# A change to a kernel

A Trainium2 kernel in raw Bass. Each change is traced through the code before it is run; then its result is given, and at the end why.

## The inputs

From the reference program:

~~~python
D_MODEL = 1024
BATCH = 1
SEQ = 128
DEPTH = 1
DEC_BATCH = 1
DEC_SEQ = 1024
PAST_LEN = 256
GRID_W = 64
N_RET_HEADS = 4
RET_DK = 256
RET_DV = 256
D_RET = N_RET_HEADS * RET_DV
D_QK = N_RET_HEADS * RET_DK
D_CONV = 1024
CONV_WIDTH = 31
D_FF = 2816
FFN_CONV_WIDTH = 3
CHUNK = 128
ROPE_BASE = 10000.0
EPS = 1e-6
GN_EPS = 1e-5
IN_COLS = 2 * D_QK + 2 * D_RET + 2 * D_CONV + 2 * D_MODEL
kernel_name = 'retention_conformer_convffn_dit_step'
_drawn_inputs = setup_inputs
def setup_inputs(seed: int = 0) -> dict:
    key = jax.random.key(seed)
    ks = jax.random.split(key, 32)
    def nrm(k, shape, scale):
        return jax.random.normal(k, shape, jnp.float32) * scale
    gamma = 1.0 - 2.0 ** (-5.0 - np.arange(N_RET_HEADS))
    base_logit = jnp.asarray(np.log(gamma) - np.log1p(-gamma), dtype=jnp.float32)
    st_shape = (DEC_BATCH, DEPTH, N_RET_HEADS, RET_DK, RET_DV)
    return {
        'x_prompt': nrm(ks[0], (BATCH, SEQ, D_MODEL), 1.0),
        'x_sample': nrm(ks[1], (DEC_BATCH, DEC_SEQ, D_MODEL), 1.0),
        'state_ret_fwd': nrm(ks[2], st_shape, 0.5),
        'state_ret_bwd': nrm(ks[3], st_shape, 0.5),
        'c': nrm(ks[4], (DEC_BATCH, D_MODEL), 1.0),
        'c_ctx': nrm(ks[5], (D_MODEL,), 1.0),
        'norm1_pre': 1.0 + nrm(ks[6], (DEPTH, D_MODEL), 0.1),
        'norm1_post': 1.0 + nrm(ks[7], (DEPTH, D_MODEL), 0.1),
        'norm2_pre': 1.0 + nrm(ks[8], (DEPTH, D_MODEL), 0.1),
        'norm2_post': 1.0 + nrm(ks[9], (DEPTH, D_MODEL), 0.1),
        'ada_w': nrm(ks[10], (DEPTH, D_MODEL, 6 * D_MODEL), D_MODEL ** -0.5),
        'ada_b': nrm(ks[11], (DEPTH, 6 * D_MODEL), 0.02),
        'w_in': nrm(ks[12], (DEPTH, D_MODEL, IN_COLS), D_MODEL ** -0.5),
        'ret_decay_fwd': base_logit[None] + nrm(ks[13], (DEPTH, N_RET_HEADS), 0.1),
        'ret_decay_bwd': base_logit[None] + nrm(ks[14], (DEPTH, N_RET_HEADS), 0.1),
        'ret_gn_w': 1.0 + nrm(ks[15], (DEPTH, D_RET), 0.1),
        'ret_w_out': nrm(ks[16], (DEPTH, D_RET, D_MODEL), D_RET ** -0.5),
        'conv_dw_w': nrm(ks[17], (DEPTH, CONV_WIDTH, D_CONV), CONV_WIDTH ** -0.5),
        'conv_dw_b': nrm(ks[18], (DEPTH, D_CONV), 0.02),
        'conv_ln_w': 1.0 + nrm(ks[19], (DEPTH, D_CONV), 0.1),
        'conv_ln_b': nrm(ks[20], (DEPTH, D_CONV), 0.02),
        'conv_w_out': nrm(ks[21], (DEPTH, D_CONV, D_MODEL), D_CONV ** -0.5),
        'w_mix_out': nrm(ks[22], (DEPTH, D_MODEL, D_MODEL), D_MODEL ** -0.5),
        'ffn_w_up': nrm(ks[23], (DEPTH, D_MODEL, 2 * D_FF), D_MODEL ** -0.5),
        'ffn_dw_w': nrm(ks[24], (DEPTH, FFN_CONV_WIDTH, 2 * D_FF), FFN_CONV_WIDTH ** -0.5),
        'ffn_dw_b': nrm(ks[25], (DEPTH, 2 * D_FF), 0.02),
        'ffn_w_down': nrm(ks[26], (DEPTH, D_FF, D_MODEL), D_FF ** -0.5),
    }
def setup_inputs(seed=0):
    import zlib
    import numpy as np
    out = dict(_drawn_inputs(seed))
    spreads = {}
    factors = {'state_ret_fwd': 27.526,
     'state_ret_bwd': 31.468,
     'conv_dw_b': 6.225,
     'conv_ln_b': 8.0,
     'ffn_dw_b': 5.188}
    for name, (base, spread) in spreads.items():
        noise = np.random.default_rng([zlib.crc32(name.encode()), seed]).standard_normal(out[name].shape)
        drawn = base * np.exp(spread * noise) if base else spread * noise
        out[name] = __import__('jax').numpy.asarray(drawn.astype(out[name].dtype))
    for name, factor in factors.items():
        out[name] = (out[name] * factor).astype(out[name].dtype)
    return out
~~~

## The kernel

This version passes the check below. Parts that the changes do not touch are left out, as marked.

~~~python
from contextlib import ExitStack
import numpy as np
import concourse.bass as bass
from concourse import mybir
P = 128
D = 1024
KT = D // P
LAT, CTX = 1024, 128
T = LAT + CTX
NT = T // P
NL = LAT // P
TG = 384
NTG = T // TG
TL = 192
NTL = T // TL
HEADS, DK, DV = 4, 256, 256
# ... lines 17 to 19 left out
FKT = FF // P
EPS, GN_EPS = 1e-6, 1e-5
GRID_W = 64
CHW = 1024
# ... lines 24 to 31 left out
AX = mybir.AxisListType
V_C, V_CC, V_N1PRE, V_N2PRE, V_LNW, V_LNB, V_CDB, V_N1POST, V_N2POST, V_ADAB = 0, 8, 16, 24, 32, 40, 48, 56, 64, 72
SH1, SC1, G1, SH2, SC2, G2 = range(6)
def shape_tables():
    nf = DK // 4
    inv = (10000.0 ** (-np.arange(nf, dtype=np.float32) / nf)).astype(np.float32)
    tok = np.arange(LAT)
# ... lines 39 to 47 left out
    scale = DK ** -0.5
    dist = np.stack([np.maximum(rel, 0), np.maximum(-rel, 0), (rel >= 0) * scale, (rel <= 0) * scale], 1)
    table = np.concatenate([pos, dist.reshape(P, 4 * P)], 1).astype(np.float32)
    return rope.reshape(NL, P, 4 * P), np.ascontiguousarray(table)
def build(nc, a, out_xp, out_xs, out_sf, out_sb):
    ctx = ExitStack()
    def sb(name, shape, dt=F32, stack=None):
        return (stack or ctx).enter_context(nc.sbuf_tensor(name, shape, dt))
    def sem(name):
        return ctx.enter_context(nc.semaphore(name))
    with ctx:
# ... lines 59 to 65 stand in the diff
        gain_d = nc.dram_tensor("gain_d", [64, P], F32, kind="Internal").ap()
        w_base = (nc.sbuf_base + 31) // 32 * 32
        W_hi = sb("W_hi", [P, 6, CHW], F32R)
        W_lo = sb("W_lo", [P, 6, CHW], F32R)
        W_raw = sb("W_raw", [P, 3, CHW])
        V0 = sb("V0", [P, P])
        VF = sb("VF", [P, 4 * FKT * 2])
        mod = sb("mod", [P, 48, 2])
        ident = sb("ident", [P, P])
        mean_w = sb("mean_w", [P, P])
        mst = sb("mst", [P, NT, 8])
        arena = (nc.sbuf_base + 31) // 32 * 32
        def at(name, shape, off, dt=F32):
            return nc.alloc_sbuf_tensor_at(name, shape, dt, offset=off)
# ... lines 80 to 105 left out
        gates = sb("gates", [P, 2, T], F32, s_U)
# ... lines 107 to 109 left out
        s_Q = ExitStack()
        gn_row = sb("gn_row", [P, D], F32, s_Q)
        gn_head = sb("gn_head", [P, 256], F32, s_Q)
        qk_st = sb("qk_st", [P, 3, 512], F32, s_Q)
        vg_st = sb("vg_st", [P, 3, 512], F32, s_Q)
        rope_c = sb("rope_c", [P, 512], F32, s_Q)
        rope_s = sb("rope_s", [P, 512], F32, s_Q)
        sb("rope_gap", [P, 2 * U_IN + 2 * T + 2 * U_OUT + 64 - (D + 256 + 6 * 512 + 2 * 512)], F32, s_Q)
# ... lines 118 to 127 stand in the diff
        qkvg = sb("qkvg", [P, NT, 4, 256], F32, s_R)
        S = sb("S", [P, NL, 2, 512], F32, s_R)
# ... lines 130 to 161 left out
        mask = sb("mask", [P, P], F32, s_R)
        mtmp = sb("mtmp", [P, 4, P], F32, s_R)
# ... lines 164 to 205 stand in the diff
            return (W_hi[:, s, :], W_lo[:, s, :]) if s < 6 else (W2_hi[:, s - 6, :], W2_lo[:, s - 6, :])
        def wraw(n, ring):
            s = n % ring
            return W_raw[:, s, :] if s < 3 else W2_raw[:, 0, :]
        def mslot(n):
# ... lines 211 to 214 left out
            return X_hi[:, n - 18, :], X_lo[:, n - 18, :]
# ... lines 216 to 228 left out
        q.dve_own = sem("dve_own")
# ... lines 230 to 240 left out
        q.ada_used = sem("ada_used")
# ... lines 242 to 258 left out
        q.adaU_ok = sem("adaU_ok")
# ... lines 260 to 308 left out
        q.rT_ok = sem("rT_ok")
        q.rT_s0 = sem("rT_s0")
# ... lines 311 to 319 stand in the diff
        q.mt_ev = sem("mt_ev")
        q.m_hi_ok = sem("m_hi_ok")
# ... lines 322 to 354 left out
        conv_st = [q.conv_st0, q.conv_st1]
        gate_st = [q.gate_st0, q.gate_st1]
# ... lines 357 to 360 left out
        cr_in = [sem(f"cr_in{g}") for g in range(NTG)]
# ... lines 362 to 379 left out
        def f_loads(i, role):
            if isinstance(i, int):
                return f_number(i, role) // 3 + 1
# ... lines 383 to 392 stand in the diff
        def T_number(j):
            return j + 1 if j < 2 else 2 * j + 1
# ... lines 395 to 402 left out
        def up_bank(kind, g):
            return (0, 1, 4)[g] if kind == 0 else (2, 3, 5)[g]
        block = ctx.enter_context(nc.Block())
        @block.sync
        def _(sp):
# ... lines 408 to 443 left out
            def q_chunk(h, e):
                g, j = e // 4, e % 4
                sp.wait_ge(q.w_lo, h * 8 + (32 + e - 3))
# ... lines 447 to 475 stand in the diff
                return gain_d[c * KT:(c + 1) * KT, :].rearrange("k p -> (k p)").partition_broadcast(P)
            wr, wc, wx = (a[n][0].rearrange("(k p) n -> p k n", p=P) for n in ("ret_w_out", "conv_w_out", "w_mix_out"))
            def m_chunk(n):
                if n == 0:
                    sp.wait_ge(q.w_lo, 64)
                if n >= 3:
# ... lines 482 to 488 stand in the diff
                    sp.dma_start(dst.rearrange("p (k n) -> p k n", k=2),
                                 wx[:, 2 * j:2 * j + 2, half * 512:(half + 1) * 512]).then_inc(wr_in[n % 3], 16)
# ... lines 491 to 498 left out
            def state_loads(h, first):
                for d, (name, slot) in enumerate((("state_ret_fwd", 0), ("state_ret_bwd", NL - 1))):
# ... lines 501 to 506 left out
            for s_ in qk_st_s + vg_st_s:
                sp.wait_ge(s_, 16 * 3)
# ... lines 509 to 513 left out
            for s_ in qk_st_s + vg_st_s:
                sp.wait_ge(s_, 16 * 3 * HEADS)
# ... lines 516 to 524 left out
            for s_, n in ((rT_s[0], 5), (rT_s[1], 4)):
# ... lines 526 to 547 stand in the diff
                if n < 8:
                    sp.dma_start(part_d[n], part_t[:, n % 2, :]).then_inc(part_st[n % 2], 16)
# ... lines 550 to 556 left out
            def xt_load(t):
# ... lines 558 to 560 left out
                sp.dma_start(xt[:, t % 2, :], x_of(t)).then_inc(xt_in[t % 2], 16)
# ... lines 562 to 571 left out
            def f_chunk(i, role):
# ... lines 573 to 577 left out
                else:
                    p, kind = role // 4, role % 2
                    sp.dma_start(dst.rearrange("p (k n) -> p k n", k=KT),
                                 wu[:, :, bass.ds(i * 256 + (p * P + kind * FF), P)]).then_inc(wr_in[f_raw(i, role)], 16)
# ... lines 582 to 591 left out
            for s_, n in ((xt_st[0], 5), (xt_st[1], 4)):
                sp.wait_ge(s_, 16 * n)
# ... lines 594 to 617 left out
        def _(pe):
            def mm(out, l, r, start, stop):
                return pe.matmul(out, l, r, start=start, stop=stop)
# ... lines 621 to 663 left out
            def u_step(i, e):
# ... lines 665 to 674 left out
                if e == 0 and not isinstance(i, int):
                    pe.wait_ge(q.adaU_ok, i)
# ... lines 677 to 684 left out
            def q_step(h, first):
                for n in range(18):
# ... lines 687 to 693 left out
                    for k in range(KT):
# ... lines 695 to 699 left out
                        mm(o, A_hi[:, t, k, :], wh, k == 0, False)
# ... lines 701 to 716 stand in the diff
            for h in range(1, HEADS):
# ... lines 718 to 727 left out
            def r_head(h, first):
# ... lines 729 to 779 left out
                for j in range(NT):
# ... lines 781 to 807 left out
                    mm(o, sm_hi[:, p, :], v_hi[:, p, :], True, False)
                    mm(o, sm_hi[:, p, :], v_lo[:, p, :], False, False)
                    mm(o, sm_lo[:, p, :], v_hi[:, p, :], False, True).then_inc(q.in_ps, 1)
# ... lines 811 to 814 left out
                turned(HEADS - 1, j)
# ... lines 816 to 830 stand in the diff
                        mm(o, wh[:, k, :], hi[:, k, tok], k == 0, False)
# ... lines 832 to 837 stand in the diff
                pe.wait_ge(q.t_dve, 5 * t + XN2)
# ... lines 839 to 841 left out
                for k in range(KT):
                    last = pe.transpose(ps[:, b0 + k // 4, (k % 4) * P:(k % 4 + 1) * P], mo[:, t % 2, k * P:(k + 1) * P], ident[:, :])
                last.then_inc(q.h2_ps, 1)
            for t in range(NT):
                for half in range(2):
# ... lines 847 to 849 left out
                    for k in range(KT):
# ... lines 851 to 853 left out
                        if half == 0 and t % 3 == 0:
                            pe.wait_ge(q.m_lo_ok, NTG * k + t // 3 + 1)
# ... lines 856 to 862 left out
            def up(i, p, kind, groups=range(NTG), first=False):
# ... lines 864 to 866 left out
                if not first:
                    pe.wait_ge((q.fa_ev, q.fg_ev)[kind], i * 2 + p)
# ... lines 869 to 872 left out
                if NTG - 1 in groups:
                    last.then_inc((q.fa_ps, q.fg_ps)[kind], 1)
            def down(i, first=False):
# ... lines 876 to 878 left out
                for n in range(2 * NT):
# ... lines 880 to 883 left out
                    tok, col = slice(t * P, (t + 1) * P), slice(half * 512, (half + 1) * 512)
# ... lines 885 to 916 left out
        def _(act):
            def copy(dst, src):
                return act.activation(dst, src, ACT.Copy)
# ... lines 920 to 935 left out
            for k in range(KT):
# ... lines 937 to 941 left out
                act.activation(h_[:, 0:LAT].rearrange("p (b n) -> p b n", b=2), ps[:, b:b + 2, :], ACT.Identity,
                               bias=mod[:, SH1 * KT + k, 0:1], scale=hscale[:, k, 0:1])
                act.activation(h_[:, LAT:T], ps[:, b + 2, 0:P], ACT.Identity,
                               bias=mod[:, SH1 * KT + k, 1:2], scale=hscale[:, k, 1:2]).then_inc(q.hT_f, 1)
# ... lines 946 to 997 left out
            act.wait_ge(q.ada_used, 48)
            for s_ in gate_st:
                act.wait_ge(s_, 16 * KT)
# ... lines 1001 to 1008 left out
            for s_ in conv_st:
                act.wait_ge(s_, 16 * KT)
# ... lines 1011 to 1015 left out
            def q_step(h, first, last):
# ... lines 1017 to 1028 left out
                for t in range(NT):
# ... lines 1030 to 1034 left out
                    src = ps[:, (9 + t) % 6, :]
                    copy(vg_st[:, t % 3, 0:256], src[:, 0:256])
# ... lines 1037 to 1062 stand in the diff
            act.wait_ge(q.dk_arg, 7)
            act.activation(dk_c[:, :, :], dk_a[:, :, :], ACT.Exp).then_inc(q.dk_exp, 1)
            act.wait_ge(q.gain_t, 1)
            copy(gmr[:, :], ps[0:64, 7, 0:P]).then_inc(q.gain_c, 1)
            for h in range(1, HEADS):
                q_step(h, False, h == HEADS - 1)
            def split_m(n):
                if n < 3:
                    act.wait_ge(q.q_ps, 18 * HEADS)
                elif n < 16:
                    act.wait_ge(q.mt_ps, NTG * (n - 2))
                else:
                    act.wait_ge(q.mt_ps, NTG * (14 if n == 16 else 15 if n == 17 else 16))
                act.wait_ge(wr_in[n % 3], 16 * (n // 3 + 1))
                copy(mslot(n)[0], wraw(n, 3)).then_inc(q.w_hi, 1)
            def r_head(h, first):
                for c in range(NT):
# ... lines 1080 to 1083 left out
                    copy(k_hi[:, s, :], qkvg[:, c, 1, :]).then_inc(q.kv_hi, 1)
                    act.wait_ge(q.vs_ok, h * NT + c + 1)
                    copy(vs_hi[:, s, :], vs[:, s, :]).then_inc(q.kv_hi, 1)
# ... lines 1087 to 1092 left out
                    if c == 6:
# ... lines 1094 to 1096 left out
                        for d in range(2):
                            ins = act.activation(mtmp[:, d, :], tab[:, NPOS + d * P:NPOS + (d + 1) * P], ACT.Exp,
                                                 scale=hd[:, 6 + d:7 + d])
                        ins.then_inc(q.mexp, 1)
                state_evac(h, NL - 1, first)
                if first:
                    for s_ in qk_st_s + vg_st_s:
                        act.wait_ge(s_, 16 * 3 * HEADS)
# ... lines 1105 to 1150 left out
            def state_evac(h, c, first):
# ... lines 1152 to 1161 left out
                else:
                    if not first:
                        act.wait_ge(q.st_f_st, h * 32)
                    copy(st_out[:, :, :, :], ps[:, b:b + 2, :].rearrange("p d (k e) -> p d k e", k=2)).then_inc(q.P_evac, 1)
# ... lines 1166 to 1169 left out
            def norm_root(h, j):
                p = j % 2
                act.wait_ge(q.gn_v, h * NT + (j + 1))
                act.activation(gstd[:, p, 1:2], gstd[:, p, 0:1], ACT.Sqrt).then_inc(q.gn_q, 1)
            def rT_out(h, j, first):
# ... lines 1175 to 1179 left out
                copy(rT_st[:, p, :, :].rearrange("p k n -> p (k n)"), ps[:, turned_bank(j), 0:256]).then_inc(q.rT_ok, 1)
# ... lines 1181 to 1196 left out
            def hi_part(g, raw, hi, which):
                act.wait_ge(cr_in[g], 16 * (which + 1))
                tok = slice(g * TG, (g + 1) * TG)
                for k in range(KT):
                    copy(hi[:, k, tok], raw[:, k, tok]).then_inc(q.cr_hi_ok, 1)
            def m_part(e):
                n, g = e // NTG - 8, e % NTG
                act.wait_ge(q.mt_ev, e + 1)
                t = slice(3 * g, 3 * g + 3)
                copy(m_hi[:, t, n, :], m_raw[:, t, n, :]).then_inc(q.m_hi_ok, 1)
            def split_f(i, role, used=None):
                if used is not None:
                    act.wait_ge(*used)
# ... lines 1210 to 1217 stand in the diff
                elif n == 14:
# ... lines 1219 to 1229 stand in the diff
                act.wait_ge(q.mo_ps, 2 * t + 2)
                if t:
                    act.wait_ge(q.t_act, 4 * (t - 1) + SQ_2)
                b0, b1 = mix_banks(t)
                act.activation(sq_junk[:, :].rearrange("p (b n) -> p b n", b=2), ps[:, b0:b1, :], ACT.Square,
                               accum_out=mst[:, t, 0:1]).then_inc(q.t_act, 1)
            def square_2(t):
                act.wait_ge(q.t_dve, 5 * t + X2)
                act.dma_start(x2_d[t], xt[:, t % 2, :]).then_inc(xt_st[t % 2], 16)
                act.wait_ge(q.t_act, 4 * t + SQ_1)
                act.activation(sq_junk[:, :], xt[:, t % 2, :], ACT.Square, accum_out=mst[:, t, 4:5]).then_inc(q.t_act, 1)
            def root(t, which):
                act.wait_ge(q.t_dve, 5 * t + (VAR_1, VAR_2)[which])
                c = 4 * which
                act.activation(mst[:, t, c + 2:c + 3], mst[:, t, c + 1:c + 2], ACT.Sqrt).then_inc(q.t_act, 1)
            def B_part(t):
                act.wait_ge(q.h2_ps, t + 1)
                b0, b1 = turn_banks(t)
                copy(B_hi[:, t, :, :].rearrange("p (b k) n -> p b (k n)", b=2), ps[:, b0:b1, :]).then_inc(q.B_hi_ok, 1)
            act.wait_ge(q.mt_ev, 16 * NTG)
# ... lines 1250 to 1263 left out
            def f_step(i, p, first=False):
                for kind in range(2):
                    ev, c0, cv = ((q.fa_ev, q.fa_c0, q.fa_c), (q.fg_ev, q.fg_c0, q.fg_c))[kind]
                    act.wait_ge((q.fa_ps, q.fg_ps)[kind], i * 2 + p + 1)
# ... lines 1268 to 1272 left out
                    copy(f_in[:, kind, 2 + LAT:2 + T], ps[:, b2, LAT - 2 * TG:TG]).then_inc(ev, 1)
                    act.wait_ge(ev, i * 2 + p + 1)
                    if not first:
                        act.wait_ge((q.gact_lo, q.fprod)[kind], i * 2 + p)
                    act.activation(f_cv[:, kind, :], f_in[:, kind, 1:1 + F_OUT], ACT.Identity,
                                   bias=VF[:, bass.ds(i * 2 + (6 * FKT + kind * FKT + p), 1)],
                                   scale=VF[:, bass.ds(i * 2 + (2 * FKT + kind * FKT + p), 1)]).then_inc(c0, 1)
# ... lines 1280 to 1472 left out
        def _(dve):
            steps = [0]
            def then(ins):
                steps[0] += 1
                ins.then_inc(q.dve_own, 1)
                dve.wait_ge(q.dve_own, steps[0])
# ... lines 1479 to 1541 left out
            def q_step(h, first):
                for t in range(NT):
# ... lines 1544 to 1548 left out
                    if t < NL:
# ... lines 1550 to 1555 left out
                        for a_ in range(2):
                            for s_ in range(2):
                                ins = dve.tensor_tensor(parts(rope_s[:, :])[:, s_, :, a_, :], parts(src)[:, s_, :, 1 - a_, :],
# ... lines 1559 to 1563 left out
                        dve.tensor_tensor(dst, rope_c[:, :], rope_s[:, :], ALU.add).then_inc(q.rope_ok, 1)
# ... lines 1565 to 1581 left out
            for m in (13, 11, 9, 7, 5, 3):
                then(dve.scalar_tensor_tensor(out=p_, in0=p_, scalar=1.0 / m, in1=zz, op0=ALU.add, op1=ALU.mult))
            then(dve.scalar_tensor_tensor(out=p_, in0=p_, scalar=1.0, in1=z_, op0=ALU.add, op1=ALU.mult))
            then(dve.tensor_scalar(p_, p_, 2.0, None, ALU.mult))
            then(dve.scalar_tensor_tensor(out=lg[:, :], in0=dec[:, :], scalar=0.0, in1=p_, op0=ALU.min, op1=ALU.subtract))
# ... lines 1587 to 1592 left out
            dve.wait_ge(q.dk_exp, 2)
# ... lines 1594 to 1621 stand in the diff
                if c == 0:
# ... lines 1623 to 1628 left out
                dve.scalar_tensor_tensor(out=S[:, c + 1, :, 0:256], in0=S[:, c, :, 0:256], scalar=hd[:, 4:5],
                                         in1=ps[:, 2 * (c % 2), :].rearrange("p (k e) -> p k e", k=2), op0=ALU.mult, op1=ALU.add).then_inc(q.Sscan, 1)
            def finish(h, j, first=False):
                p = j % 2
                dve.wait_ge(q.gn_q, h * NT + (j + 1))
                dve.reciprocal(gstd[:, p, 2:3], gstd[:, p, 1:2]).then_inc(q.gn_r, 1)
# ... lines 1635 to 1637 left out
                dve.tensor_scalar(o_y[:, p, :], o_o[:, p, :], bn2[:, p, 0:1], gstd[:, p, 2:3], ALU.subtract, ALU.mult).then_inc(q.y_ok, 1)
            def r_head(h, first):
# ... lines 1640 to 1643 left out
                for c in range(NT):
# ... lines 1645 to 1654 left out
                    if c == 8:
                        dve.wait_ge(q.mexp, h + 1)
                        for d in range(2):
                            ins = dve.tensor_tensor(mtmp[:, 2 + d, :], mtmp[:, d, :], tab[:, NPOS + (2 + d) * P:NPOS + (3 + d) * P], ALU.mult)
                        ins.then_inc(q.mask_ok, 1)
                        dve.wait_ge(q.mask_ok, h * 2 + 1)
                        dve.tensor_tensor(mask[:, :], mtmp[:, 2, :], mtmp[:, 3, :], ALU.add).then_inc(q.mask_ok, 1)
                if first:
                    for s_ in qk_st_s + vg_st_s:
                        dve.wait_ge(s_, 16 * 3 * HEADS)
                def T_part(j):
                    p = j % 2
                    dve.wait_ge(q.Tv_hi, h * 2 * NT + T_number(j))
                    dve.tensor_tensor(T_lo[:, p, :], ps[:, 4 + p, :], Fv(T_hi[:, p, :]), ALU.subtract).then_inc(q.T_lo_ok, 1)
# ... lines 1669 to 1680 left out
                def bwd(c):
                    dve.wait_ge(q.Sscan, h * 14 + (13 - c))
                    dve.scalar_tensor_tensor(out=S[:, c, :, 256:512], in0=S[:, c + 1, :, 256:512], scalar=hd[:, 5:6],
                                             in1=S[:, c, :, 256:512], op0=ALU.mult, op1=ALU.add).then_inc(q.Sscan, 1)
# ... lines 1685 to 1696 left out
                for j in range(NT):
# ... lines 1698 to 1701 left out
                    if j >= 1:
                        dve.wait_ge(q.oa_ok, h * NL + j)
                        dve.scalar_tensor_tensor(out=o_b[:, p, :], in0=ps[:, p, 256:512], scalar=hd[:, 1:2],
                                                 in1=o_a[:, p, :], op0=ALU.mult, op1=ALU.add).then_inc(q.ob_ok, 1)
# ... lines 1706 to 1711 left out
                    if j >= 1:
                        dve.wait_ge(q.ob_ok, h * NL + j)
                        dve.tensor_tensor(o_o[:, p, :], o_, o_b[:, p, :], ALU.add).then_inc(q.o_ok, 1)
# ... lines 1715 to 1722 left out
                    dve.tensor_scalar(gstd[:, p, 0:1], bn2[:, p, 1:2], GN_EPS, None, ALU.add).then_inc(q.gn_v, 1)
# ... lines 1724 to 1728 left out
            def lo_part(g, raw, hi, lo, which):
                tok = slice(g * TG, (g + 1) * TG)
# ... lines 1731 to 1737 stand in the diff
                    if g == 0:
                        dve.wait_ge(gate_in[n % 2], 16 * (n // 2 + 1))
# ... lines 1740 to 1752 stand in the diff
                    t = slice(3 * g, 3 * g + 3)
                    if g == 0:
# ... lines 1755 to 1773 stand in the diff
                dve.wait_ge(q.t_act, 4 * t + (SQ_1, SQ_2)[which])
                dve.tensor_scalar(mst[:, t, c + 1:c + 2], mst[:, t, c:c + 1], 1.0 / D, EPS, ALU.mult, ALU.add).then_inc(q.t_dve, 1)
            def residual(t):
                p = t % 2
                dve.wait_ge(q.t_act, 4 * t + ROOT_1)
                then(dve.reciprocal(mst[:, t, 3:4], mst[:, t, 2:3]))
# ... lines 1780 to 1788 left out
                dve.tensor_tensor(xt[:, p, :], xt[:, p, :], mo[:, p, :], ALU.add).then_inc(q.t_dve, 1)
            def second_norm(t):
# ... lines 1791 to 1795 left out
                dve.tensor_tensor(mo[:, p, :], mo[:, p, :], sh2_row[:, :], ALU.add).then_inc(q.t_dve, 1)
            def B_lo_part(t):
# ... lines 1798 to 1800 left out
                dve.tensor_tensor(flat(B_lo[:, t, :, :]), ps[:, b0:b1, :], Fv(flat(B_hi[:, t, :, :])), ALU.subtract).then_inc(q.B_lo_ok, 1)
# ... lines 1802 to 1880 left out
~~~

## The check

Each version is built for the chip and then run in the instruction-level simulator with its race detector on. The run must end, and the outputs must be finite and agree with the reference within bounds. A version can fail by a data race, a semaphore race, a deadlock, NaN or inf, wrong values, a read of memory that it has not written, or a refusal by the build. The simulator fills memory that was never written with NaN and refuses most reads of bytes that still belong to an earlier tile. The race detector takes semaphore waits and drains, with what follows from them, as order. Queue order serves between TensorE's matmuls and transposes, except in the row-tile case below; on another engine it does not order a compute instruction's write after an earlier compute instruction's read, whatever the distance. It also counts as data races, when nothing orders them, two engines on one PSUM bank and 32-partition quadrant, reads included; two matmuls from different row tiles of one tiling mode into one bank and quadrant; and two Pool instructions in which different Q7 cores both read or both write the same 16 partitions, the cores being counted from each operand's start partition. A wait on an engine's compute instruction covers its earlier compute instructions. Most reads of SBUF or PSUM bytes last written under another tensor's name are refused, padding included.

## Change 1, to the kernel above

~~~diff
--- before.py
+++ after.py
@@ -59,7 +59,6 @@
         conv_d = nc.dram_tensor("conv_d", [KT, P, T], F32, kind="Internal").ap()
         gate_d = nc.dram_tensor("gate_d", [2, KT, P, T], F32, kind="Internal").ap()
         qkvg_d = nc.dram_tensor("qkvg_d", [HEADS, NT, P, 1024], F32, kind="Internal").ap()
-        c_d = nc.dram_tensor("c_d", [KT, P, T], F32, kind="Internal").ap()
         part_d = nc.dram_tensor("part_d", [KT, P, T], F32, kind="Internal").ap()
         rT_d = nc.dram_tensor("rT_d", [KT, P, T], F32, kind="Internal").ap()
         x2_d = nc.dram_tensor("x2_d", [NT, P, D], F32, kind="Internal").ap()
@@ -118,10 +117,6 @@
         rope = sb("rope", [P, 3, 2, 256], F32, s_Q)
         gm1 = sb("gm1", [P, 64], F32, s_Q)
         gmr = sb("gmr", [64, P], F32, s_Q)
-        lnb = sb("lnb", [P, KT, TL], F32, s_Q)
-        ln_a = sb("ln_a", [P, TL], F32, s_Q)
-        ln_sq = sb("ln_sq", [P, 2, TL], F32, s_Q)
-        ln_acc = sb("ln_acc", [P, TL], F32, s_Q)
         s_Q.close()
         s_L.close()
         s_R = ExitStack()
@@ -164,42 +159,45 @@
         s_R.close()
         w_hi_at, w_lo_at = w_base, w_base + 6 * CHW * 4
         act_bytes = KT * T * 4
-        c_at = arena
-        r_at = arena + 2 * act_bytes
+        r_at = arena
+        c_at = arena + 2 * act_bytes
         c_hi = at("c_hi", [P, KT, T], c_at, F32R)
         c_lo = at("c_lo", [P, KT, T], c_at + act_bytes, F32R)
         c_raw = at("c_raw", [P, KT, T], c_at + act_bytes)
         r_hi = at("r_hi", [P, KT, T], r_at, F32R)
         r_lo = at("r_lo", [P, KT, T], r_at + act_bytes, F32R)
         r_raw = at("r_raw", [P, KT, T], r_at + act_bytes)
-        m_hi = at("m_hi", [P, NT, KT, P], c_at, F32R)
-        m_lo = at("m_lo", [P, NT, KT, P], c_at + act_bytes, F32R)
-        m_raw = at("m_raw", [P, NT, KT, P], c_at + act_bytes)
-        B_hi = at("B_hi", [P, NT, KT, P], c_at, F32R)
-        B_lo = at("B_lo", [P, NT, KT, P], c_at + act_bytes, F32R)
+        m_hi = at("m_hi", [P, NT, KT, P], r_at, F32R)
+        m_lo = at("m_lo", [P, NT, KT, P], r_at + act_bytes, F32R)
+        m_raw = at("m_raw", [P, NT, KT, P], r_at + act_bytes)
+        B_hi = at("B_hi", [P, NT, KT, P], r_at, F32R)
+        B_lo = at("B_lo", [P, NT, KT, P], r_at + act_bytes, F32R)
         gate_t = at("gate_t", [P, 2, T], w_hi_at + 3 * CHW * 4)
         part_t = at("part_t", [P, 2, T], w_lo_at + 3 * CHW * 4)
         sq_junk = at("sq_junk", [P, D], w_hi_at + 3 * CHW * 4)
         sh2_row = at("sh2_row", [P, D], w_lo_at + 3 * CHW * 4)
-        X_hi = at("X_hi", [P, 6, CHW], r_at, F32R)
-        X_lo = at("X_lo", [P, 6, CHW], r_at + 6 * CHW * 4, F32R)
-        mo = at("mo", [P, 2, D], r_at + 12 * CHW * 4)
-        xt = at("xt", [P, 2, D], r_at + 14 * CHW * 4)
-        g1_row = at("g1_row", [P, D], r_at + 16 * CHW * 4)
-        s2_row = at("s2_row", [P, D], r_at + 17 * CHW * 4)
-        y_acc = at("y_acc", [P, NT, D], r_at)
+        X_hi = at("X_hi", [P, 6, CHW], c_at, F32R)
+        X_lo = at("X_lo", [P, 6, CHW], c_at + 6 * CHW * 4, F32R)
+        mo = at("mo", [P, 2, D], c_at + 12 * CHW * 4)
+        xt = at("xt", [P, 2, D], c_at + 14 * CHW * 4)
+        g1_row = at("g1_row", [P, D], c_at + 16 * CHW * 4)
+        s2_row = at("s2_row", [P, D], c_at + 17 * CHW * 4)
+        y_acc = at("y_acc", [P, NT, D], c_at)
         up32 = lambda x: (x + 31) // 32 * 32
-        f_at = r_at + NT * D * 4
+        f_at = c_at + NT * D * 4
         fc_at = f_at + up32(2 * F_IN * 4)
         g_at = fc_at + up32(2 * F_OUT * 4)
         f_in = at("f_in", [P, 2, F_IN], f_at)
         f_cv = at("f_cv", [P, 2, F_OUT], fc_at)
         g_hi = at("g_hi", [P, 2, T], g_at, F32R)
         g_lo = at("g_lo", [P, 2, T], g_at + 2 * T * 4, F32R)
-        x2t = at("x2t", [P, NT, D], c_at)
-        g2_row = at("g2_row", [P, 2, D], c_at + NT * D * 4)
-        ej = at("ej", [P, D], c_at + (NT + 2) * D * 4)
-        est = at("est", [P, NT, 4], c_at + (NT + 3) * D * 4)
+        c_sq = at("c_sq", [P, KT, T], c_at)
+        ln_a = at("ln_a", [P, 2, TG], w_hi_at + 3 * CHW * 4 + 2 * T * 4)
+        ln_v = at("ln_v", [P, 2, TG], w_lo_at + 3 * CHW * 4 + 2 * T * 4)
+        x2t = at("x2t", [P, NT, D], r_at)
+        g2_row = at("g2_row", [P, 2, D], r_at + NT * D * 4)
+        ej = at("ej", [P, D], r_at + (NT + 2) * D * 4)
+        est = at("est", [P, NT, 4], r_at + (NT + 3) * D * 4)
         ps = ctx.enter_context(nc.psum_tensor("ps", [P, 8, 512], F32))
         def wslot(n, ring):
             s = n % ring
@@ -311,9 +309,8 @@
         q.rT_s1 = sem("rT_s1")
         q.ln_dve = sem("ln_dve")
         q.ln_act = sem("ln_act")
+        q.ln_own = sem("ln_own")
         q.ln_pe = sem("ln_pe")
-        q.ln_in = sem("ln_in")
-        q.c_st = sem("c_st")
         q.cr_hi_ok = sem("cr_hi_ok")
         q.cr_lo_ok = sem("cr_lo_ok")
         q.mt_ps = sem("mt_ps")
@@ -383,10 +380,17 @@
             return i * 2 + (1 + (role + 4 if role in (2, 3) else role - 2) // 3)
         SQ_1, ROOT_1, SQ_2, ROOT_2 = 1, 2, 3, 4
         VAR_1, MO, X2, VAR_2, XN2 = 1, 2, 3, 4, 5
-        LN_D, LN_A = KT + 4, 2 * KT + 1
-        LN_SUM, LN_CENTRED, LN_ACC, LN_VAR, LN_SCALED = 1, 2, 2, KT + 3, KT + 4
-        LN_PE = {8: (0, 0), 11: (1, 0), 13: (0, 1), 16: (1, 1)}
-        LN_AT = {9: (0, 0), 10: (1, 0), 12: (2, 0), 14: (0, 1), 15: (1, 1), 17: (2, 1)}
+        LN_MEAN, LN_VAR = {2: 0, 5: 1, 8: 2}, {6: 0, 9: 1, 13: 2}
+        LN_PE_MEAN, LN_PE_VAR = (1, 2, 4), (3, 5, 6)
+        LN_DVE = {0: [("sum", 0)], 3: [("centre", 0), ("sum", 1)], 5: [("squares", 0)], 6: [("centre", 1), ("eps", 0), ("sum", 2)],
+                  8: [("scale", 0), ("squares", 1)], 9: [("centre", 2), ("eps", 1)], 11: [("scale", 1), ("squares", 2)],
+                  13: [("split", 0), ("eps", 2)], 15: [("scale", 2)], 17: [("split", 1)], 20: [("split", 2)]}
+        LN_ACT = {4: [("square", 0)], 6: [("square", 1), ("root", 0)], 8: [("silu", 0)], 9: [("square", 2), ("root", 1)],
+                  11: [("silu", 1)], 13: [("root", 2)], 15: [("silu", 2)]}
+        ln_done = {}
+        for plan in (LN_DVE, LN_ACT):
+            made = [x for e in sorted(plan) for x in plan[e] if x[0] not in ("split", "silu")]
+            ln_done.update({x: n + 1 for n, x in enumerate(made)})
         OUT = [NL] + list(range(NL))
         def turned_bank(j):
             return 2 if j < NT - 2 else 4 + (j - (NT - 2))
@@ -447,29 +451,11 @@
                 for s in range(2):
                     sp.dma_start(wraw(e, 4).rearrange("p (k s n) -> p k s n", k=2, s=2)[:, :, s, :],
                                  w_in_s[:, 2 * j:2 * j + 2, 2 * g + s, bass.ds(h * 256, 256)]).then_inc(wl_in[e % 4], 16)
-            def ln_load(l):
-                if l == 0:
-                    for s_ in conv_st:
-                        sp.wait_ge(s_, 16 * KT)
-                    sp.wait_ge(q.ada_used, 48)
-                    for s_ in gate_st:
-                        sp.wait_ge(s_, 16 * KT)
-                else:
-                    sp.wait_ge(q.c_st, 16 * l)
-                sp.dma_start(lnb[:, :, :], conv_d[:, :, l * TL:(l + 1) * TL].rearrange("k p n -> p k n")).then_inc(q.ln_in, 16)
             for e in range(8):
                 q_chunk(0, e)
-            for e in range(8):
-                q_chunk(1, e)
             for h in range(1, HEADS):
-                ln_load(2 * (h - 1))
-                if h + 1 < HEADS:
-                    for e in range(4):
-                        q_chunk(h + 1, e)
-                ln_load(2 * (h - 1) + 1)
-                if h + 1 < HEADS:
-                    for e in range(4, 8):
-                        q_chunk(h + 1, e)
+                for e in range(8):
+                    q_chunk(h, e)
             sp.wait_ge(q.gain_c, 1)
             sp.dma_start(gain_d, gmr[:, :]).then_inc(q.gain_st, 16)
             def row_of(c):
@@ -482,7 +468,7 @@
                     sp.wait_ge(q.w_lo, N_L + n - 2)
                 dst = wraw(n, 3)
                 if n < 16:
-                    w, m = (wc, n) if n < 8 else (wr, n - 8)
+                    w, m = (wr, n) if n < 8 else (wc, n - 8)
                     sp.dma_start(dst.rearrange("p (k n) -> p k n", k=KT), w[:, :, m * P:(m + 1) * P]).then_inc(wr_in[n % 3], 16)
                 else:
                     half, j = (n - 16) // 4, (n - 16) % 4
@@ -526,22 +512,20 @@
                 sp.wait_ge(s_, 16 * n * HEADS)
             sp.sem_inc(q.mem_free, 1)
             def gate_load(n):
-                w, m = (1, n) if n < 8 else (0, n - 8)
+                w, m = (0, n) if n < 8 else (1, n - 8)
                 sp.dma_start(gate_t[:, n % 2, :], gate_d[w, m]).then_inc(gate_in[n % 2], 16)
             def part_load(n):
                 sp.wait_ge(part_st[n % 2], 16 * 4)
                 sp.dma_start(part_t[:, n % 2, :], part_d[n - 8]).then_inc(part_in[n % 2], 16)
-            for s_ in [q.c_st]:
-                sp.wait_ge(s_, 16 * NTL)
             for g in range(NTG):
                 tok = slice(g * TG, (g + 1) * TG)
-                sp.dma_start(c_raw[:, :, tok], c_d[:, :, tok].rearrange("k p n -> p k n")).then_inc(cr_in[g], 16)
+                sp.dma_start(r_raw[:, :, tok], rT_d[:, :, tok].rearrange("k p n -> p k n")).then_inc(cr_in[g], 16)
             gate_load(0)
             gate_load(1)
             for g in range(NTG):
                 tok = slice(g * TG, (g + 1) * TG)
-                sp.wait_ge(q.cr_hi_ok, KT * (g + 1))
-                sp.dma_start(r_raw[:, :, tok], rT_d[:, :, tok].rearrange("k p n -> p k n")).then_inc(cr_in[g], 16)
+                sp.wait_ge(cr_in[g], 16)
+                sp.dma_start(c_raw[:, :, tok], conv_d[:, :, tok].rearrange("k p n -> p k n")).then_inc(cr_in[g], 16)
             for n in range(16):
                 m_chunk(n + 3)
                 sp.wait_ge(q.mt_ev, NTG * (n + 1))
@@ -701,16 +685,6 @@
                         mm(o, A_hi[:, t, k, :], wl, False, False)
                         last = mm(o, A_lo[:, t, k, :], wh, False, k == KT - 1)
                     last.then_inc(q.q_ps, 1)
-                    if not first and n in LN_PE:
-                        l = 2 * (h - 1) + LN_PE[n][1]
-                        (ln_mean, ln_var)[LN_PE[n][0]](l)
-            def ln_mean(l):
-                pe.wait_ge(q.ln_dve, LN_D * l + LN_SUM)
-                pe.wait_ge(q.adaU_ok, 4)
-                mm(ps[:, 6, 0:TL], mean_w[:, :], ln_a[:, :], True, True).then_inc(q.ln_pe, 1)
-            def ln_var(l):
-                pe.wait_ge(q.ln_dve, LN_D * l + LN_ACC + KT)
-                mm(ps[:, 6, 0:TL], mean_w[:, :], ln_acc[:, :], True, True).then_inc(q.ln_pe, 1)
             q_step(0, True)
             pe.wait_ge(q.mod_ok, 4)
             pe.transpose(ps[0:64, 7, 0:P], gm1[:, :], ident[:, :]).then_inc(q.gain_t, 1)
@@ -816,15 +790,15 @@
             pe.wait_ge(q.rT_ok, HEADS * NT)
             pe.wait_ge(q.o_ok, HEADS * NT)
             def tile(n):
-                hi, lo = (c_hi, c_lo) if n < 8 else (r_hi, r_lo)
+                hi, lo = (r_hi, r_lo) if n < 8 else (c_hi, c_lo)
                 pe.wait_ge(q.w_lo, N_L + n + 1)
                 wh, wl = (x.rearrange("p (k n) -> p k n", k=KT) for x in mslot(n))
                 for g in range(NTG):
                     e = NTG * n + g
-                    if e >= 2:
-                        pe.wait_ge(q.mt_ev, e - 1)
+                    if e >= 4:
+                        pe.wait_ge(q.mt_ev, e - 3)
                     tok = slice(g * TG, (g + 1) * TG)
-                    o = ps[:, e % 2, 0:TG]
+                    o = ps[:, e % 4, 0:TG]
                     for k in range(KT):
                         if n in (0, 8):
                             pe.wait_ge(q.cr_lo_ok, n // 8 * NTG * KT + g * KT + k + 1)
@@ -832,6 +806,16 @@
                         mm(o, wh[:, k, :], lo[:, k, tok], False, False)
                         last = mm(o, wl[:, k, :], hi[:, k, tok], False, k == KT - 1)
                     last.then_inc(q.mt_ps, 1)
+                    if e in LN_MEAN:
+                        ln_mean(LN_MEAN[e])
+                    if e in LN_VAR:
+                        ln_var(LN_VAR[e])
+            def ln_mean(g):
+                pe.wait_ge(q.ln_dve, ln_done["sum", g])
+                mm(ps[:, 6, 0:TG], mean_w[:, :], ln_a[:, g % 2, :], True, True).then_inc(q.ln_pe, 1)
+            def ln_var(g):
+                pe.wait_ge(q.ln_dve, ln_done["squares", g])
+                mm(ps[:, 7, 0:TG], mean_w[:, :], ln_v[:, g % 2, :], True, True).then_inc(q.ln_pe, 1)
             for n in range(16):
                 tile(n)
             def h2_turns(t):
@@ -1037,26 +1021,7 @@
                     act.activation(vg_st[:, t % 3, 256:512], src[:, 256:512], ACT.Silu).then_inc(q.vg_evac, 1)
                     if t:
                         vg_store(t - 1)
-                    if not first and 9 + t in LN_AT:
-                        step, l = LN_AT[9 + t]
-                        (ln_squares, ln_root, ln_silu)[step](2 * (h - 1) + l)
                 vg_store(NT - 1)
-            def ln_squares(l):
-                act.wait_ge(q.ln_dve, LN_D * l + LN_CENTRED)
-                for k in range(KT):
-                    if k >= 2:
-                        act.wait_ge(q.ln_dve, LN_D * l + LN_ACC + k - 1)
-                    act.activation(ln_sq[:, k % 2, :], lnb[:, k, :], ACT.Square).then_inc(q.ln_act, 1)
-            def ln_root(l):
-                act.wait_ge(q.ln_dve, LN_D * l + LN_VAR)
-                act.activation(ln_a[:, :], ln_acc[:, :], ACT.Sqrt).then_inc(q.ln_act, 1)
-            def ln_silu(l):
-                act.wait_ge(q.ln_dve, LN_D * l + LN_SCALED)
-                for k in range(KT):
-                    act.activation(lnb[:, k, :], lnb[:, k, :], ACT.Silu, bias=V0[:, V_LNB + k:V_LNB + k + 1],
-                                   scale=V0[:, V_LNW + k:V_LNW + k + 1]).then_inc(q.ln_act, 1)
-                act.wait_ge(q.ln_act, LN_A * (l + 1))
-                act.dma_start(c_d[:, :, l * TL:(l + 1) * TL].rearrange("k p n -> p k n"), lnb[:, :, :]).then_inc(q.c_st, 16)
             q_step(0, True, False)
             act.wait_ge(q.dk_arg, 1)
             act.activation(lgt[:, 1, :], lgt[:, 0, :], ACT.Exp, scale=-1.0).then_inc(q.dk_exp, 1)
@@ -1210,8 +1175,25 @@
                 slot = f_raw(i, role)
                 act.wait_ge(wr_in[slot], (f_loads(i, role) + M_CHUNKS // 3) * 16)
                 copy(W_hi[:, role, :], W_raw[:, slot, :]).then_inc(q.w_hi, 1)
+            def ln_square(g):
+                act.wait_ge(q.ln_dve, ln_done["centre", g])
+                tok = slice(g * TG, (g + 1) * TG)
+                act.activation(c_sq[:, :, tok], c_raw[:, :, tok], ACT.Square).then_inc(q.ln_act, 1)
+            def ln_root(g):
+                act.wait_ge(q.ln_dve, ln_done["eps", g])
+                act.activation(ln_v[:, g % 2, :], ln_v[:, g % 2, :], ACT.Sqrt).then_inc(q.ln_act, 1)
+            def ln_silu(g):
+                act.wait_ge(q.ln_dve, ln_done["scale", g])
+                tok = slice(g * TG, (g + 1) * TG)
+                for k in range(KT):
+                    act.activation(c_raw[:, k, tok], c_raw[:, k, tok], ACT.Silu, bias=V0[:, V_LNB + k:V_LNB + k + 1],
+                                   scale=V0[:, V_LNW + k:V_LNW + k + 1]).then_inc(q.ln_own, 1)
+                for k in range(KT):
+                    act.wait_ge(q.ln_own, KT * g + k + 1)
+                    copy(c_hi[:, k, tok], c_raw[:, k, tok]).then_inc(q.cr_hi_ok, 1)
+            ln_step = {"square": ln_square, "root": ln_root, "silu": ln_silu}
             for g in range(NTG):
-                hi_part(g, c_raw, c_hi, 0)
+                hi_part(g, r_raw, r_hi, 0)
             for n in range(16):
                 if n + 3 < 16:
                     split_m(n + 3)
@@ -1219,11 +1201,11 @@
                     split_m(16)
                 elif n == 15:
                     split_m(17)
-                if 2 <= n < 2 + NTG:
-                    hi_part(n - 2, r_raw, r_hi, 1)
-                if n >= 8:
-                    for g in range(NTG):
-                        m_part(NTG * n + g)
+                for e in range(NTG * n, NTG * n + NTG):
+                    for what, g in LN_ACT.get(e, ()):
+                        ln_step[what](g)
+                    if n >= 8:
+                        m_part(e)
             for n in range(18, M_CHUNKS):
                 split_m(n)
             def square_1(t):
@@ -1594,28 +1576,8 @@
             then(dve.tensor_scalar(dkt[:, :, 0:2], dk_c[:, :, 0:2], DK ** -0.5, None, ALU.mult))
             then(dve.tensor_copy(dkt[:, :, 2:6], dk_c[:, :, 2:6]))
             then(dve.tensor_copy(dkt[:, :, 6:8], lg[:, :].rearrange("p (d h) -> p h d", d=2)))
-            def ln_group(l):
-                dve.wait_ge(q.ln_in, 16 * (l + 1))
-                dve.tensor_reduce(ln_a[:, :], lnb[:, :, :].rearrange("p k t -> p t k"), AX.X, ALU.add).then_inc(q.ln_dve, 1)
-                dve.wait_ge(q.ln_pe, 2 * l + 1)
-                over_k = lambda x: x.unsqueeze(1).broadcast_to([P, KT, TL])
-                dve.tensor_tensor(lnb[:, :, :], lnb[:, :, :], over_k(ps[:, 6, 0:TL]), ALU.subtract).then_inc(q.ln_dve, 1)
-                for k in range(KT):
-                    dve.wait_ge(q.ln_act, LN_A * l + k + 1)
-                    if k:
-                        dve.wait_ge(q.ln_dve, LN_D * l + LN_ACC + k)
-                        dve.tensor_tensor(ln_acc[:, :], ln_acc[:, :], ln_sq[:, k % 2, :], ALU.add).then_inc(q.ln_dve, 1)
-                    else:
-                        dve.tensor_copy(ln_acc[:, :], ln_sq[:, k % 2, :]).then_inc(q.ln_dve, 1)
-                dve.wait_ge(q.ln_pe, 2 * l + 2)
-                dve.tensor_scalar(ln_acc[:, :], ps[:, 6, 0:TL], GN_EPS, None, ALU.add).then_inc(q.ln_dve, 1)
-                dve.wait_ge(q.ln_act, LN_A * l + KT + 1)
-                then(dve.reciprocal(ln_acc[:, :], ln_a[:, :]))
-                dve.tensor_tensor(lnb[:, :, :], lnb[:, :, :], over_k(ln_acc[:, :]), ALU.mult).then_inc(q.ln_dve, 1)
             for h in range(1, HEADS):
                 q_step(h, False)
-                ln_group(2 * (h - 1))
-                ln_group(2 * (h - 1) + 1)
             dve.wait_ge(q.q_ps, 18 * HEADS)
             def fwd(h, c, first):
                 dve.wait_ge(q.P_ps, h * NT + c + 1)
@@ -1731,7 +1693,7 @@
                 for k in range(KT):
                     dve.wait_ge(q.cr_hi_ok, (which * NTG + g) * KT + k + 1)
                     dve.tensor_tensor(lo[:, k, tok], raw[:, k, tok], Fv(hi[:, k, tok]), ALU.subtract).then_inc(q.cr_lo_ok, 1)
-            def c_tile(n):
+            def first_tile(n):
                 for g in range(NTG):
                     e = NTG * n + g
                     tok = slice(g * TG, (g + 1) * TG)
@@ -1740,13 +1702,15 @@
                         if n >= 2:
                             dve.wait_ge(part_st[n % 2], 16 * (n // 2))
                     dve.wait_ge(q.mt_ps, e + 1)
-                    dve.tensor_tensor(part_t[:, n % 2, tok], ps[:, e % 2, 0:TG], gate_t[:, n % 2, tok], ALU.mult).then_inc(q.mt_ev, 1)
+                    dve.tensor_tensor(part_t[:, n % 2, tok], ps[:, e % 4, 0:TG], gate_t[:, n % 2, tok], ALU.mult).then_inc(q.mt_ev, 1)
+                    for what, lg_ in LN_DVE.get(e, ()):
+                        ln_step[what](lg_)
             def m_lo_part(e):
                 n, g = e // NTG - 8, e % NTG
                 t = slice(3 * g, 3 * g + 3)
                 dve.wait_ge(q.m_hi_ok, e - 8 * NTG + 1)
                 dve.tensor_tensor(m_lo[:, t, n, :], m_raw[:, t, n, :], Fv(m_hi[:, t, n, :]), ALU.subtract).then_inc(q.m_lo_ok, 1)
-            def r_tile(n):
+            def second_tile(n):
                 for g in range(NTG):
                     e = NTG * n + g
                     tok = slice(g * TG, (g + 1) * TG)
@@ -1755,19 +1719,42 @@
                         dve.wait_ge(gate_in[n % 2], 16 * (n // 2 + 1))
                         dve.wait_ge(part_in[n % 2], 16 * (n // 2 - 3))
                     dve.wait_ge(q.mt_ps, e + 1)
-                    then(dve.tensor_tensor(gate_t[:, n % 2, tok], ps[:, e % 2, 0:TG], gate_t[:, n % 2, tok], ALU.mult))
+                    then(dve.tensor_tensor(gate_t[:, n % 2, tok], ps[:, e % 4, 0:TG], gate_t[:, n % 2, tok], ALU.mult))
                     dve.tensor_tensor(m_raw[:, t, n - 8, :], gate_t[:, n % 2, tok].rearrange("p (t n) -> p t n", n=P),
                                       part_t[:, n % 2, tok].rearrange("p (t n) -> p t n", n=P), ALU.add).then_inc(q.mt_ev, 1)
                     if e > 8 * NTG:
                         m_lo_part(e - 1)
+            def ln_sum(g):
+                dve.wait_ge(cr_in[g], 32)
+                tok = slice(g * TG, (g + 1) * TG)
+                if g >= 2:
+                    dve.wait_ge(q.ln_pe, LN_PE_MEAN[g - 2])
+                dve.tensor_reduce(ln_a[:, g % 2, :], c_raw[:, :, tok].rearrange("p k t -> p t k"), AX.X, ALU.add).then_inc(q.ln_dve, 1)
+            over_k = lambda x: x.unsqueeze(1).broadcast_to([P, KT, TG])
+            def ln_centre(g):
+                dve.wait_ge(q.ln_pe, LN_PE_MEAN[g])
+                tok = slice(g * TG, (g + 1) * TG)
+                dve.tensor_tensor(c_raw[:, :, tok], c_raw[:, :, tok], over_k(ps[:, 6, 0:TG]), ALU.subtract).then_inc(q.ln_dve, 1)
+            def ln_squares(g):
+                dve.wait_ge(q.ln_act, ln_done["square", g])
+                tok = slice(g * TG, (g + 1) * TG)
+                dve.tensor_reduce(ln_v[:, g % 2, :], c_sq[:, :, tok].rearrange("p k t -> p t k"), AX.X, ALU.add).then_inc(q.ln_dve, 1)
+            def ln_eps(g):
+                dve.wait_ge(q.ln_pe, LN_PE_VAR[g])
+                dve.tensor_scalar(ln_v[:, g % 2, :], ps[:, 7, 0:TG], GN_EPS, None, ALU.add).then_inc(q.ln_dve, 1)
+            def ln_scale(g):
+                dve.wait_ge(q.ln_act, ln_done["root", g])
+                then(dve.reciprocal(ln_a[:, g % 2, :], ln_v[:, g % 2, :]))
+                tok = slice(g * TG, (g + 1) * TG)
+                dve.tensor_tensor(c_raw[:, :, tok], c_raw[:, :, tok], over_k(ln_a[:, g % 2, :]), ALU.mult).then_inc(q.ln_dve, 1)
+            ln_step = {"sum": ln_sum, "centre": ln_centre, "squares": ln_squares, "eps": ln_eps, "scale": ln_scale,
+                       "split": lambda g: lo_part(g, c_raw, c_hi, c_lo, 1)}
             for g in range(NTG):
-                lo_part(g, c_raw, c_hi, c_lo, 0)
+                lo_part(g, r_raw, r_hi, r_lo, 0)
             for n in range(8):
-                c_tile(n)
-                if 2 <= n < 2 + NTG:
-                    lo_part(n - 2, r_raw, r_hi, r_lo, 1)
+                first_tile(n)
             for n in range(8, 16):
-                r_tile(n)
+                second_tile(n)
             m_lo_part(16 * NTG - 1)
             def variance(t, which):
                 c = 4 * which
~~~

### Trace

1. The diff, hunk by hunk.
   - `c_d`, `lnb`, `ln_a`, `ln_sq` and `ln_acc` leave the Q-phase memory.
   - `r_*` moves to `arena` and `c_*` to `arena + 2 * act_bytes`. The `m_*`, `B_*` and `x2t` overlays follow r; the `X_*`, `mo`, `xt` and `y_acc` overlays follow c.
   - `c_sq` lies on `c_hi`. New `ln_a` and `ln_v` [P, 2, TG] lie behind `gate_t` and `part_t`.
   - Semaphores: `ln_own` is added; `ln_in` and `c_st` go.
   - The plan tables are replaced and `ln_done` holds the counts.
   - SP: `ln_load` goes, weights and gates swap order, `r_raw` loads first and `c_raw` comes straight from `conv_d`.
   - PE: tiles rotate over banks 0-3; LN matmuls use banks 6 and 7.
   - ACT: square, root and silu run inside the tile loop.
   - DVE: sum, centre, squares, eps, scale and split run after chosen tile evacuations.

2. Space. `act_bytes` = 8*1152*4 = 36864. `ln_a` starts at 12288 + 9216 = 21504 in W_hi and takes 2*384*4 = 3072, ending at 24576 = 6*1024*4. The fit is exact; `ln_v` matches it in W_lo. The M chunks below 18 appear to rotate over slots 0-2 (`split_m(16)` waits for tile 13), though the body of `mslot` is left out. `ln_a` is at slot 5, whose Q-phase weights are consumed before `q.q_ps` reaches 18*HEADS, which DVE awaits.

3. Removed waits. `ln_load` held SP's waits on `conv_st`, `gate_st` and `ada_used`. Does the `conv_d` read stay ordered after its stores? ACT still runs `for s_ in conv_st: act.wait_ge(s_, 16 * KT)` and the gate form before its Q steps, then issues the vg stores. SP waits for `vg_st_s` at 16 * 3 * HEADS, so the order follows. The removed `adaU_ok` wait in `ln_mean` is replaced by PE's later waits on `rT_ok` and `o_ok`, both late in their engines; the writer of `mean_w` is left out.

4. Load semaphores. SP loads r with `cr_in[g]` += 16, waits `sp.wait_ge(cr_in[g], 16)`, then loads c into the same semaphore. ACT's wait for 16 can be met only by r, and DVE's wait for 32 needs both. That is unambiguous. Weights `wr`, gate 0 and `r_hi` now serve tiles 0-7; `wc`, gate 1 and `c_hi` serve 8-15, consistently.

5. Counts by hand. DVE: sum0=1, centre0=2, sum1=3, squares0=4, centre1=5, eps0=6, sum2=7, scale0=8, squares1=9, centre2=10, eps1=11, scale1=12, squares2=13, eps2=14, scale2=15. ACT: square0=1, square1=2, root0=3, square2=4, root1=5, root2=6. PE: mean0=1, mean1=2, var0=3, mean2=4, var1=5, var2=6, which agrees with `LN_PE_MEAN` and `LN_PE_VAR`.

6. Deadlock question, first trips. DVE after e=5 waits for square0. ACT reaches it at n=1 after `split_m(4)`, which wants `mt_ps` 6, posted by e=5. PE's e=5 needs `mt_ev` 2 and, earlier, mean0 needs `ln_dve` 1. No cycle. Middle: DVE after e=8 wants root0; ACT is at n=2 after `split_m(5)` (`mt_ps` 9, posted before mean2). Last: DVE after e=15 wants root2, behind `split_m(7)` (`mt_ps` 15), and root2 needs eps2=14, which needs var2 after e=13. It progresses.

7. PSUM of the LN. mean1 overwrites bank 6 after `ln_dve` 3, past centre0=2; mean2 waits for 7, past centre1=5. In bank 7, var1 waits for 9, past eps0=6; var2 waits for 13, past eps1=11. These are ordered. Tile e writes bank e%4 after `mt_ev` e-3, so e=4 waits for evacuation 0, which read bank 0. The banks given by `mix_banks` for the following phase, and the waits there, are left out, so nothing rests on them.

8. The two-slot `ln_a`: who writes each slot, and who reads it?
   - `ln_sum(g)` writes `ln_a[:, g % 2, :]`; PE's `ln_mean(g)` reads it.
   - `ln_scale(g)` also writes it: `then(dve.reciprocal(ln_a[:, g % 2, :], ln_v[:, g % 2, :]))`.
   - Slot 0: sum0 at e=0, sum2 at e=6 (after `ln_pe` 1), then the reciprocal of scale0 at e=8.
   - PE reads sum2's value in mean2, issued only after tile e=8's matmuls, on `ln_dve` 7.

   So the reciprocal of group 0 replaces the sum of group 2 in the slot mean2 reads. Does DVE wait for mean2 (`ln_pe` 4) before it?

9. DVE's waits before that reciprocal. Evacuation e=8 waits for `mt_ps` 9, which is incremented by tile e=8's last matmul, issued before mean2. eps0 waited for `ln_pe` 3, which is var0, also before mean2. `ln_scale(0)` itself waits for `ln_act` 3.

   On ACT, root0 follows `split_m(5)` (`mt_ps` 9), square1 (`ln_dve` 5) and eps0 (`ln_dve` 6); none depends on mean2. The first DVE wait for `ln_pe` 4 is in `ln_centre(2)`, after e=9, later than the write. mean2 waits for `ln_dve` 7 and not for scale0. Nothing orders PE's read of `ln_a[:, 0, :]` against DVE's write. If the write came first, group 2 would also be centred by a wrong mean; in practice the read probably runs first, because root0 has more work in front of it.

10. The other slots. scale1 writes `ln_a` slot 1 after mean1 was read (centre1 waited for `ln_pe` 2). scale2 writes slot 0 after centre2 waited for `ln_pe` 4. For `ln_v`, squares2 overwrites slot 0 after var0 (eps0 waited), root0 and the reciprocal, which `then` completes. The scale0 reciprocal against mean2 is uncovered.

11. `c_sq` on `c_hi`: silu(g) writes `c_hi` after scale(g). For g=0, squares0=4 precedes scale0=8; for g=1, 9 precedes 12; for g=2, 13 precedes 15. `c_raw` becomes `c_lo` per k after `cr_hi_ok`, and `c_lo` is written before PE reads it under that name. `m_*` on r is written from e=24, after `mt_ps` 25, past tile 7.

12. Weighing. The count tables, banks, loads and overlays close. The unordered pair on `ln_a[:, 0, :]`, DVE's reciprocal of group 0 against PE's mean matmul of group 2, is present in every build; the semaphores never join the two. The race detector goes by semaphore order, so timing does not hide it. The forecast is a data race in the first run, met before the output comparison.

Verdict before the run: it fails with a data race (chance of passing: 4 in 100).

### Result

The version failed with a data race.

~~~text
RaceCondition: Single-core race (core 0)
WRITE(ln_a_76) without proper synchronization with prior op READ(ln_a_76) which is PE instruction #5830, but this WRITE is only synchronized with PE instructions through #5829.
Prior Instruction I-5201 :  PE Matmult wait:S[ln_dve]>=7 out=[dt.float32@ps_set+3072:[[4096, 128], [1, 384]]] in=[dt.float32@ln_a_76_set:[[768, 128], [1, 384]], dt.float32@mean_w_set:[[128, 128], [1, 128]]] start_tensor_calc=True stop_tensor_calc=True tile_size=(128, 128) tile_position=(0, 0)  update:S[ln_pe]++1
Current Instruction I-13055 : DVE Reciprocal wait:S[ln_act]>=3 out=[dt.float32@ln_a_76_set:[[768, 128], [1, 384]]] in=[dt.float32@ln_v_77_set:[[768, 128], [1, 384]]]  update:S[dve_own]++1
~~~

## Trying a fix

Step 9 found it: the DVE Reciprocal in `ln_scale(0)` follows only PE #5829, while #5830 is mean2, the Matmult waiting for `ln_dve` 7. The repair must stop `ln_scale` borrowing `ln_a`; keeping the reciprocal in `ln_v` needs no new wait.

~~~diff
--- before.py
+++ after.py
@@ -1745,7 +1745,7 @@
             def ln_scale(g):
                 dve.wait_ge(q.ln_act, ln_done["root", g])
-                then(dve.reciprocal(ln_a[:, g % 2, :], ln_v[:, g % 2, :]))
+                then(dve.reciprocal(ln_v[:, g % 2, :], ln_v[:, g % 2, :]))
                 tok = slice(g * TG, (g + 1) * TG)
-                dve.tensor_tensor(c_raw[:, :, tok], c_raw[:, :, tok], over_k(ln_a[:, g % 2, :]), ALU.mult).then_inc(q.ln_dve, 1)
+                dve.tensor_tensor(c_raw[:, :, tok], c_raw[:, :, tok], over_k(ln_v[:, g % 2, :]), ALU.mult).then_inc(q.ln_dve, 1)
             ln_step = {"sum": ln_sum, "centre": ln_centre, "squares": ln_squares, "eps": ln_eps, "scale": ln_scale,
                        "split": lambda g: lo_part(g, c_raw, c_hi, c_lo, 1)}
~~~

Only the sums now write `ln_a`, and sum2 waits for mean0. The new late read of `ln_v` slot 0 by scale0 (`ln_dve` 8) precedes squares2, which waits for square2, itself behind `ln_dve` 10. Counts and space stay the same. The remaining risk is later: the mix phase may use banks 0-3 behind left-out waits written for two rotating banks, and the run stopped before reaching it. Chance of passing: 80 in 100.

The patched version passed the check.

With the reciprocal in `ln_v` the check found no unordered access, with no wait added; it was simulated only, not run on a chip. The patch cures the fault and gives up no overlap and no part of the change. The try's "must" was too strong: a wait for `ln_pe` 4 in `ln_scale(0)` before the reciprocal would also order the write, at the price of holding DVE for mean2. The forecast's risk in the mix banks was a guess at left-out lines; the run shows no failure there.

## Why change 1 failed

The deciding rule is in the Trainium skill's page "Trainium Architecture — The Big Picture": engines run in parallel, synchronise only through semaphores, and unsynchronised access to the same memory is a real hazard. A chip could centre group 2 by a wrong mean; it was not run there.

Before the change `ln_group(l)` finished one group before the next sum, and its reciprocal wrote `ln_acc`. ACT's root wrote `ln_a` only after `LN_VAR`, which DVE posted after `ln_pe` 2l+2, past the mean matmul.

The trace in hindsight. The verdict before the run was right. Steps 8 and 9 decided it, and both hold: they name the slot, both instructions and the missing wait. The result confirms that the checker takes tile e=8's `mt_ps` increment as covering only matmuls up to that one, not mean2 behind it. Step 9's remark that the read "probably runs first" is a guess the result does not settle for a chip. Step 1 is wrong to list `c_d` with the Q-phase memory: it was a DRAM tensor made by `nc.dram_tensor`; nothing in the verdict rests on that. Steps 2, 3 and 7 touch left-out lines (`mslot`, the writer of `mean_w`, `mix_banks`); the pass of the patched version shows no failure there in the simulator.

To carry over. When a pipelined step reuses a rotating slot as scratch for an earlier group, check that its write is ordered, by a direct wait or by a chain of waits, after the other engine's read of the later group's value already placed there. A wait on that engine's preceding instruction does not cover the read.
